# A change to a kernel

A Trainium2 kernel in Tile for eight cores. Each change is traced through the code before it is run; then its result is given, and at the end why.

## The inputs

From the reference program:

~~~python
D_MODEL = 1024
BATCH = 1
SEQ = 2048
DEPTH = 1
GRID_W = 64
D_MIX = 1024
EPS = 1e-6
HG_HEADS = 4
HG_DK = 128
HG_DV = 128
HG_KW = HG_HEADS * HG_DK
HG_VW = HG_HEADS * HG_DV
CHUNK = 64
ATT_HEADS = 8
ATT_KV_HEADS = 2
ATT_DH = 64
ATT_GROUP = ATT_HEADS // ATT_KV_HEADS
ATT_QW = ATT_HEADS * ATT_DH
ATT_KVW = ATT_KV_HEADS * ATT_DH
ROPE_THETA = 10000.0
Q_BLOCK = 128
D_IN = 2 * HG_KW + HG_KW + 2 * HG_VW + ATT_QW + 2 * ATT_KVW
D_FF = -(-8 * D_MODEL // (3 * 256)) * 256
kernel_name = "hybrid_hgrn2_axial_gqa_encoder"
_drawn_inputs = setup_float32
def setup_float32(seed: int = 0) -> dict:
    key = jax.random.key(0)
    ks = jax.random.split(key, 16)
    f32 = jnp.float32
    gain = lambda k, shape: 1.0 + 0.02 * jax.random.normal(k, shape, f32)
    return {
        "x": jax.random.normal(ks[0], (BATCH, SEQ, D_MODEL), f32),
        "norm1_w": gain(ks[1], (DEPTH, D_MODEL)),
        "w_in": jax.random.normal(ks[2], (DEPTH, D_MODEL, D_IN), f32) * D_MODEL ** -0.5,
        "lb_logits": 0.5 * jax.random.normal(ks[3], (2, DEPTH + 1, HG_KW), f32),
        "hg_norm_w": gain(ks[4], (DEPTH, HG_DV)),
        "q_norm_w": gain(ks[5], (DEPTH, ATT_DH)),
        "k_norm_w": gain(ks[6], (DEPTH, ATT_DH)),
        "att_norm_w": gain(ks[7], (DEPTH, ATT_QW)),
        "w_out": jax.random.normal(ks[8], (DEPTH, D_MIX, D_MODEL), f32) * D_MIX ** -0.5,
        "norm2_w": gain(ks[9], (DEPTH, D_MODEL)),
        "w_gate_up": jax.random.normal(ks[10], (DEPTH, D_MODEL, 2 * D_FF), f32) * D_MODEL ** -0.5,
        "w_down": jax.random.normal(ks[11], (DEPTH, D_FF, D_MODEL), f32) * D_FF ** -0.5,
        "final_norm_w": gain(ks[12], (D_MODEL,)),
    }
def setup_float32(seed=0):
    import zlib
    import numpy as np
    out = dict(_drawn_inputs(seed))
    spreads = {}
    factors = {'lb_logits': 3.491,
     'hg_norm_w': 7.853,
     'q_norm_w': 4.456,
     'k_norm_w': 4.398,
     'att_norm_w': 4.717,
     'norm2_w': 4.733,
     'final_norm_w': 2.893}
    for name, (base, spread) in spreads.items():
        noise = np.random.default_rng([zlib.crc32(name.encode()), seed]).standard_normal(out[name].shape)
        drawn = base * np.exp(spread * noise) if base else spread * noise
        out[name] = jnp.asarray(drawn.astype(out[name].dtype))
    for name, factor in factors.items():
        out[name] = (out[name] * factor).astype(out[name].dtype)
    return out
def setup_inputs():
    return {k: jnp.asarray(v).astype(jnp.bfloat16) for k, v in setup_float32(0).items()}
~~~

## The kernel

This version passes the check below.

~~~python
import numpy as np
import concourse.bass as bass
from concourse.libnrt import TRN2_NUM_CORES_PER_NODE, PhysicalAddress
from concourse.replica_groups import get_dma_mask_from_physical, logical_to_physical_core_id
from concourse import mybir
from concourse.kernels.custom_comms.mesh import tile_mesh_allgather_device, tile_mesh_alltoall_device
ACT = mybir.ActivationFunctionType
ALU = mybir.AluOpType
AX = mybir.AxisListType
F32 = mybir.dt.float32
BF = mybir.dt.bfloat16
U8 = mybir.dt.uint8
GROUPS = [list(range(8))]
ROW = ("core_a", "core_b", "hbm")
EPS = 1e-6
def input_shard_spec():
    return {"x": (None, ROW, None)}
def _rope_table():
    t = np.arange(2048)
    freqs = 10000.0 ** (-np.arange(0, 32, 2, dtype=np.float32) / np.float32(32))
    row = (t // 64).astype(np.float32)
    col = (t % 64).astype(np.float32)
    ang = np.concatenate([row[:, None] * freqs, col[:, None] * freqs], axis=-1).astype(np.float32)
    return np.concatenate([np.cos(ang), np.sin(ang)], axis=-1).astype(np.float32)
def _masks():
    s = np.arange(128)[:, None]
    t = np.arange(128)[None, :]
    return np.concatenate([s <= t, s >= t], axis=1).astype(np.uint8)
def kernel(tc, ins, outs):
    nc = tc.nc
    out = outs[0][0]
    x_in = ins["x"][0]
    w_in = ins["w_in"][0].rearrange("(k p) c -> p k c", p=128)
    w_out = ins["w_out"][0].rearrange("(k p) c -> p k c", p=128)
    w_gu = ins["w_gate_up"][0].rearrange("(k p) c -> p k c", p=128)
    w_dn = ins["w_down"][0].rearrange("(k p) c -> p k c", p=128)
    rope_dram = nc.inline_tensor(_rope_table(), name="rope_tab")
    mask_dram = nc.inline_tensor(_masks(), name="mask_tab")
    ident_dram = nc.inline_tensor(np.eye(128, dtype=np.float32).astype(mybir.dt.np(BF)) if hasattr(mybir.dt, "np") else _bf_eye(), name="ident_tab")
    pid = nc.sync.partition_id()
    V, S, G, T, D = nc.vector, nc.scalar, nc.gpsimd, nc.tensor, nc.sync
    def bc(ap, shape):
        return ap.to_broadcast(shape)
    from contextlib import ExitStack
    with ExitStack() as st:
        P = st.enter_context(tc.sbuf_pool(name="persist", bufs=1))
        W = st.enter_context(tc.sbuf_pool(name="wts", bufs=1))
        R = st.enter_context(tc.sbuf_pool(name="rot", bufs=2))
        PS = st.enter_context(tc.psum_pool(name="ps", bufs=2))
        eps_t = P.tile([128, 1], F32, name="eps_t")
        V.memset(eps_t[:], EPS)
        warm = P.tile([128, 1], F32, name="warm")
        S.activation(warm[:], eps_t[:], ACT.Tanh)
        x_sb = P.tile([128, 2, 1024], BF, name="x_sb")
        for t in range(2):
            D.dma_start(out=x_sb[:, t, :], in_=x_in[t * 128:(t + 1) * 128, :])
        n1b = P.tile([128, 1024], BF, name="n1b", tag="bw", bufs=1)
        D.dma_start(out=n1b[:], in_=ins["norm1_w"][0].partition_broadcast(128))
        ident = P.tile([128, 128], BF, name="ident")
        D.dma_start(out=ident[:], in_=ident_dram[:, :])
        prow = P.tile([64, 128], BF, name="prow")
        G.memset(prow[:], 0.0)
        D1 = dict(tag="u8", bufs=11)
        D2 = dict(tag="d2", bufs=11)
        wkv = W.tile([128, 8, 256], BF, name="wkv", **D2)
        D.dma_start(out=wkv[:], in_=w_in[:, :, 3072:3328])
        wsec = {}
        def load_sec(name, c0):
            w = W.tile([128, 8, 512], BF, name="w_" + name, **D1)
            D.dma_start(out=w[:], in_=w_in[:, :, c0:c0 + 512])
            wsec[name] = w
        qkw = P.tile([128, 2, 64], BF, name="qkw")
        D.dma_start(out=qkw[:, 0, :], in_=ins["q_norm_w"][0].partition_broadcast(128))
        D.dma_start(out=qkw[:, 1, :], in_=ins["k_norm_w"][0].partition_broadcast(128))
        rope = P.tile([128, 2, 64], F32, name="rope")
        D.dma_start(out=rope[:], in_=rope_dram[bass.ds(pid * 256, 256), :].rearrange("(t p) c -> p t c", p=128))
        load_sec("ff", 512)
        load_sec("fb", 1024)
        D.dma_start(out=prow[13:29, :], in_=ins["lb_logits"].rearrange("d l (h p) -> (d l h) p", p=128))
        D.dma_start(out=prow[8:12, :], in_=ins["att_norm_w"][0].rearrange("(k p) -> k p", p=128))
        D.dma_start(out=prow[12:13, :], in_=ins["hg_norm_w"][:, :])
        D.dma_start(out=prow[29:37, :], in_=ins["norm2_w"][0].rearrange("(k p) -> k p", p=128))
        load_sec("aq", 2560)
        load_sec("uq", 0)
        load_sec("ug", 2048)
        load_sec("ui", 1536)
        mask = P.tile([128, 2, 128], U8, name="mask")
        D.dma_start(out=mask[:], in_=mask_dram[:, :].rearrange("p (d t) -> p d t", d=2))
        vr = W.tile([128, 2, 1024], BF, name="vr", **D2)
        vi = vr[:, 0, :].rearrange("p (t f) -> p t f", t=2)
        rmask = vr[:, 1, :]
        mS = W.tile([128, 2, 2, 4, 128], BF, name="mS", **D2)
        ones = P.tile([128, 128], BF, name="ones")
        G.memset(ones[:], 1.0)
        nhalf = P.tile([128, 16], F32, name="nhalf")
        G.memset(nhalf[:], -0.5)
        G.memset(mS[:], 0.0)
        G.memset(rmask, 1.0)
        G.memset(rmask.rearrange("p (c t) -> p c t", t=64)[:, :, 0:1], 0.0)
        def rstd_of(dst, ss, n, inv):
            G.tensor_scalar(out=dst, in0=ss, scalar1=inv, scalar2=EPS, op0=ALU.mult, op1=ALU.add)
            G.tensor_tensor(out=dst, in0=dst, in1=nhalf[:, 0:n], op=ALU.pow)
        hT = W.tile([128, 8, 256], BF, name="hT", **D2)
        for t in range(2):
            h = R.tile([128, 1024], BF, name="h", tag="hrow")
            ss = R.tile([128, 1], F32, name="ss1", tag="ss1")
            S.activation(h[:], x_sb[:, t, :], ACT.Square, accum_out=ss[:])
            rs = R.tile([128, 1], F32, name="rs1", tag="rs1")
            rstd_of(rs[:], ss[:], 1, 1.0 / 1024)
            for hf in (slice(0, 512), slice(512, 1024)):
                hlast = V.scalar_tensor_tensor(out=h[:, hf], in0=x_sb[:, t, hf], scalar=rs[:], in1=n1b[:, hf], op0=ALU.mult, op1=ALU.mult)
            hp = PS.tile([128, 8, 128], BF, name="hp", tag="mm")
            for k in range(8):
                T.transpose(hp[:, k, :], h[:, k * 128:(k + 1) * 128], ident[:])
            V.tensor_copy(out=hT[:, 0:4, t * 128:(t + 1) * 128], in_=hp[:, 0:4])
            S.copy(out=hT[:, 4:8, t * 128:(t + 1) * 128], in_=hp[:, 4:8])
        with tc.issue_after(hlast.ins):
            qka = R.tile([128, 2, 64], F32, name="qka", tag="jb", bufs=1)
            V.scalar_tensor_tensor(out=qka[:], in0=qkw[:], scalar=-1.0, in1=qkw[:], op0=ALU.mult, op1=ALU.max)
            qkm = P.tile([128, 2], F32, name="qkm")
            V.tensor_reduce(out=qkm[:], in_=qka[:], op=ALU.max, axis=AX.X)
            shift = P.tile([128, 1], F32, name="shift")
            V.scalar_tensor_tensor(out=shift[:], in0=qkm[:, 0:1], scalar=-4.0, in1=qkm[:, 1:2], op0=ALU.mult, op1=ALU.mult)
            rt = P.tile([128, 2, 2, 4, 32], F32, name="rt")
            for qk in range(2):
                wv = qkw[:, qk, :].rearrange("p (j e) -> p j e", e=2)
                for t in range(2):
                    for kind, (cs, e) in enumerate([(0, 0), (1, 1), (1, 0), (0, 1)]):
                        sc = 0.125 if qk == 0 else 1.0
                        V.scalar_tensor_tensor(out=rt[:, t, qk, kind, :], in0=rope[:, t, cs * 32:cs * 32 + 32], scalar=sc,
                                               in1=wv[:, :, e], op0=ALU.mult, op1=ALU.mult)
        def rope_norm(ps_ap, nh, t, qk, dst_view):
            sqx = W.tile([128, 2, 8, 64], F32, name="sqx", **D2)
            sq = sqx[:, 0]
            S.activation(sq[:, 0:nh, :], ps_ap, ACT.Square)
            ssq = R.tile([128, 8], F32, name="ssq", tag="ssq")
            V.tensor_reduce(out=ssq[:, 0:nh], in_=sq[:, 0:nh, :], op=ALU.add, axis=AX.X)
            rq = R.tile([128, 8], F32, name="rq", tag="rq")
            rstd_of(rq[:, 0:nh], ssq[:, 0:nh], nh, 1.0 / 64)
            xn = sqx[:, 1]
            V.tensor_tensor(out=xn[:, 0:nh, :], in0=ps_ap, in1=bc(rq[:, 0:nh].unsqueeze(2), [128, nh, 64]), op=ALU.mult)
            xv = xn[:, 0:nh, :].rearrange("p h (j e) -> p h j e", e=2)
            tmp = W.tile([128, 4, 8, 32], F32, name="ropetmp", **D2)
            for kind, e in enumerate([0, 1, 0, 1]):
                eng = V if kind < 2 else G
                eng.tensor_tensor(out=tmp[:, kind, 0:nh, :], in0=xv[:, :, :, e],
                                  in1=bc(rt[:, t, qk, kind, :].unsqueeze(1), [128, nh, 32]), op=ALU.mult)
            V.tensor_tensor(out=dst_view[:, :, 0:32], in0=tmp[:, 0, 0:nh, :], in1=tmp[:, 1, 0:nh, :], op=ALU.subtract)
            G.tensor_tensor(out=dst_view[:, :, 32:64], in0=tmp[:, 2, 0:nh, :], in1=tmp[:, 3, 0:nh, :], op=ALU.add)
        kvp = P.tile([128, 772], BF, name="kvp")
        KV = P.tile([128, 8, 772], BF, name="KV")
        vview = kvp[:, 512:772].rearrange("p (t v d) -> p t v d", t=2, v=2)
        G.memset(vview[:, :, :, 64:65], 1.0)
        EG = mybir.EngineType
        man = ExitStack()
        man.enter_context(tc.manual_schedule(engines={EG.PE}))
        kv_ps = PS.tile([128, 2, 256], F32, name="kv_ps", tag="mm")
        for t in range(2):
            for k in range(8):
                T.matmul(kv_ps[:, t, :], lhsT=hT[:, k, t * 128:(t + 1) * 128], rhs=wkv[:, k, :], start=(k == 0), stop=(k == 7))
        def proj_T(name, use):
            ps = PS.tile([128, 4, 256], F32, name="pT_" + name, tag="st")
            for h in range(4):
                for k in range(8):
                    T.matmul(ps[:, h, :], lhsT=wsec[name][:, k, h * 128:(h + 1) * 128], rhs=hT[:, k, :],
                             start=(k == 0), stop=(k == 7))
            for h in (1, 3):
                use(slice((h - 1) * 256, (h + 1) * 256), ps[:, h - 1:h + 1, :].rearrange("p h t -> p (h t)"))
        tg = W.tile([128, 2, 1024], F32, name="tg", **D1)
        gg = W.tile([128, 2, 1032], F32, name="gg", **D1)
        bb = W.tile([128, 2, 1024], F32, name="bb", **D1)
        EE = W.tile([128, 4, 1024], BF, name="EE", **D1)
        qk3 = W.tile([128, 4, 1024], BF, name="qk3", **D1)
        G.memset(gg[:, :, 0:8], 0.0)
        def silu_of(idx):
            svt = W.tile([128, 1024], F32, name="sv", **D2)
            def use(cs, ps):
                sv = svt[:, cs]
                with tc.issue_after(lns[-1].ins):
                    tanhs.append(S.activation(sv, ps, ACT.Tanh, scale=0.5))
                V.scalar_tensor_tensor(out=qk3[:, idx, cs], in0=sv, scalar=1.0, in1=ps, op0=ALU.add, op1=ALU.mult)
            return use
        last = []
        tanhs = []
        def gate_of(d):
            def use(cs, ps):
                last.append(S.activation(tg[:, d, cs], ps, ACT.Tanh, scale=0.5))
            return use
        kzs = []
        for t in range(2):
            ps = kv_ps[:, t, :]
            S.copy(out=vview[:, t, :, 0:64], in_=ps[:, 128:256].rearrange("p (v d) -> p v d", v=2))
            kn = R.tile([128, 2, 64], F32, name="kn", tag="kn", bufs=1)
            rope_norm(ps[:, 0:128].rearrange("p (v d) -> p v d", v=2), 2, t, 1, kn[:])
            kz = R.tile([128, 2, 128], BF, name="kz", tag="kz")
            for v in range(2):
                hi, lo = (slice(0, 64), slice(64, 128)) if v == 0 else (slice(64, 128), slice(0, 64))
                V.tensor_copy(out=kz[:, v, hi], in_=kn[:, v, :])
                V.tensor_tensor(out=kz[:, v, lo], in0=kn[:, v, :], in1=kz[:, v, hi], op=ALU.subtract)
                G.memset(kz[:, v, lo.start:lo.start + 1], 1.0)
            kzs.append(kz)
        pT_ps = PS.tile([128, 64], BF, name="pT_ps", tag="mm")
        T.transpose(pT_ps[:, 0:64], prow[0:64, :], ident[0:64, 0:64])
        pT = P.tile([128, 37], F32, name="pT")
        V.tensor_copy(out=pT[:], in_=pT_ps[:, 0:37])
        n2w = pT[:, 29:37]
        attw = pT[:, 8:12]
        hgw_half = P.tile([128, 1], F32, name="hgw_half")
        V.tensor_scalar(out=hgw_half[:], in0=pT[:, 12:13], scalar1=0.5, scalar2=None, op0=ALU.mult)
        lbv = pT[:, 13:29].rearrange("p (d l h) -> p d l h", d=2, l=2)
        lth = P.tile([128, 2, 4], F32, name="lth")
        V.tensor_tensor(out=lth[:], in0=lbv[:, :, 0, :], in1=lbv[:, :, 1, :], op=ALU.subtract)
        S.activation(lth[:], lth[:], ACT.Tanh, scale=0.5)
        Ac = P.tile([128, 2, 4], F32, name="Ac")
        Bc = P.tile([128, 2, 4], F32, name="Bc")
        nAc = P.tile([128, 2, 4], F32, name="nAc")
        V.tensor_scalar(out=Ac[:], in0=lth[:], scalar1=-0.25, scalar2=0.25, op0=ALU.mult, op1=ALU.add)
        V.tensor_scalar(out=Bc[:], in0=lth[:], scalar1=0.25, scalar2=0.75, op0=ALU.mult, op1=ALU.add)
        V.tensor_scalar(out=nAc[:], in0=lth[:], scalar1=0.25, scalar2=-0.25, op0=ALU.mult, op1=ALU.add)
        proj_T("ff", gate_of(0))
        proj_T("fb", gate_of(1))
        lns = []
        for d in range(2):
            for h in range(4):
                hs = slice(h * 256, (h + 1) * 256)
                with tc.issue_after(last[-1].ins):
                    lns.append(S.activation(gg[:, d, 8 + h * 256:8 + (h + 1) * 256], tg[:, d, hs], ACT.Ln,
                                            bias=Bc[:, d, h:h + 1], scale=Ac[:, d, h:h + 1]))
                G.tensor_scalar(out=qk3[:, 1 + d, hs], in0=tg[:, d, hs], scalar1=nAc[:, d, h:h + 1],
                                scalar2=Ac[:, d, h:h + 1], op0=ALU.mult, op1=ALU.add)
        for t in range(2):
            kT_ps = PS.tile([128, 2, 128], BF, name="kT_ps", tag="mm")
            for v in range(2):
                T.transpose(kT_ps[:, v, :], kzs[t][:, v, :], ident[:])
            kv_done = S.copy(out=kvp[:, 0:512].rearrange("p (v c) -> p v c", v=2)[:, :, t * 128:(t + 1) * 128], in_=kT_ps[:])
        with tc.collective(replica_groups=GROUPS, shared_outs=[KV[:]], sems=1) as cc:
            inc = cc.remote_dma_broadcast_einops(KV[:], kvp[:], remote_sem=cc.sems[0], repeat="R p f -> S p R f")
            kv_sent = cc.last_trigger
            cc.wait_inc(cc.sems[0], inc, acquire=[KV[:]])
        def after(dma, inst):
            tc.add_manual_dep(dma.ins, inst.ins.name, mybir.DependencyInfo(mybir.DependencyClass.Sync, mybir.DependencyReason.DATA),
                              reason="weights behind the exchange")
        q_ps = []
        for t in range(2):
            ps = PS.tile([128, 512], F32, name="q_ps", tag="pv" if t == 0 else "mm")
            for k in range(8):
                T.matmul(ps[:], lhsT=hT[:, k, t * 128:(t + 1) * 128], rhs=wsec["aq"][:, k, :], start=(k == 0), stop=(k == 7))
            q_ps.append(ps)
        qz = {}
        qzA = P.tile([128, 2, 2, 4, 128], BF, name="qzA")
        qns = []
        def q_rows(t):
            qn = W.tile([128, 8, 2, 64], BF, name="qn", **D2)
            rope_norm(q_ps[t][:].rearrange("p (h d) -> p h d", d=64), 8, t, 0, qn[:, :, 0, :])
            with tc.issue_after(kv_sent.ins):
                G.tensor_copy(out=qn[:, :, 1, :], in_=qn[:, :, 0, :])
                G.memset(qn[:, 0:4, 1, 0:1], 0.0)
                G.memset(qn[:, 4:8, 0, 0:1], 0.0)
            qns.append(qn)
        q_rows(0)
        q1s = R.tile([128, 512], F32, name="q1s", tag="hrow")
        S.copy(out=q1s[:], in_=q_ps[1][:])
        q_ps[1] = q1s
        def q_T(t):
            for v in range(2):
                qT_ps = PS.tile([128, 4, 128], BF, name="qT_ps", tag="mm" if t == 0 else "pv")
                for g in range(4):
                    T.transpose(qT_ps[:, g, :], qns[t][:, v * 4 + g, :, :].rearrange("p v d -> p (v d)"), ident[:])
                z = qzA[:, t, v]
                V.tensor_copy(out=z, in_=qT_ps[:])
                qz[t, v] = z
        qin = W.tile([128, 2, 1024], BF, name="qin", **D2)
        kin = W.tile([128, 2, 1024], BF, name="kin", **D2)
        qx = W.tile([128, 2, 1024], BF, name="qx", **D2)
        kE = W.tile([128, 2, 1024], BF, name="kE", **D2)
        kp = W.tile([128, 2, 1024], BF, name="kp", **D2)
        qs = W.tile([128, 2, 512], BF, name="qs", **D2)
        V.tensor_tensor_scan(out=bb[:, 0, :], data0=rmask, data1=gg[:, 0, 8:1032], initial=0.0, op0=ALU.mult, op1=ALU.add)
        V.tensor_tensor_scan(out=bb[:, 1, :], data0=gg[:, 1, 7:1031], data1=rmask, initial=0.0, op0=ALU.add, op1=ALU.mult)
        b4 = bb[:].rearrange("p d (h c t) -> p d h c t", h=4, c=4)
        g4 = gg[:, 1, 8:1032].rearrange("p (h c t) -> p h c t", h=4, c=4)
        ref = P.tile([128, 2, 4, 4], F32, name="ref")
        tot = P.tile([128, 2, 4, 4], F32, name="tot")
        dif = P.tile([128, 2, 4, 4], F32, name="dif")
        V.tensor_copy(out=ref[:, 0], in_=b4[:, 0, :, :, 31])
        V.tensor_copy(out=tot[:, 0], in_=b4[:, 0, :, :, 63])
        V.tensor_copy(out=ref[:, 1], in_=b4[:, 1, :, :, 32])
        V.tensor_tensor(out=tot[:, 1], in0=b4[:, 1, :, :, 63], in1=g4[:, :, :, 63], op=ALU.add)
        for d in range(2):
            bv = bb[:, d, :].rearrange("p (hc t) -> p hc t", t=64)
            V.tensor_tensor(out=bv, in0=bv, in1=bc(ref[:, d].rearrange("p h c -> p (h c)").unsqueeze(2), [128, 16, 64]),
                            op=ALU.subtract)
            S.activation(EE[:, 2 * d + 1, :], bb[:, d, :], ACT.Exp, scale=(-1.0 if d == 0 else 1.0))
        V.tensor_tensor(out=dif[:], in0=tot[:], in1=ref[:], op=ALU.subtract)
        sca = P.tile([128, 2, 2, 4, 4], F32, name="sca")
        scb = P.tile([128, 2, 4, 6], F32, name="scb")
        V.memset(scb[:], 0.0)
        pairs = P.tile([128, 2, 4, 4], F32, name="pairs")
        G.memset(pairs[:], 0.0)
        for d in range(2):
            fi, se, t2 = d, 1 - d, 1 - d
            lr = (dif if d == 0 else ref)[:, d].rearrange("p h (t i) -> p h t i", i=2)
            br = (ref if d == 0 else dif)[:, d].rearrange("p h (t i) -> p h t i", i=2)
            to = tot[:, d].rearrange("p h (t i) -> p h t i", i=2)
            kEl = sca[:, 0, d].rearrange("p h (t i) -> p h t i", i=2)
            qxl = sca[:, 1, d].rearrange("p h (t i) -> p h t i", i=2)
            V.tensor_tensor(out=kEl[:, :, :, fi], in0=lr[:, :, :, fi], in1=to[:, :, :, se], op=ALU.add)
            V.tensor_copy(out=kEl[:, :, :, se], in_=lr[:, :, :, se])
            G.tensor_tensor(out=pairs[:, d].rearrange("p h (t i) -> p h t i", i=2)[:, :, :, fi], in0=lr[:, :, :, fi], in1=br[:, :, :, se], op=ALU.add)
            G.tensor_copy(out=qxl[:, :, :, fi], in_=br[:, :, :, fi])
            G.tensor_tensor(out=qxl[:, :, :, se], in0=br[:, :, :, se], in1=to[:, :, :, fi], op=ALU.add)
            G.tensor_copy(out=scb[:, d, :, 2:4], in_=qxl[:, :, t2, :])
            G.tensor_tensor(out=scb[:, d, :, 4:5], in0=to[:, :, t2, 0:1], in1=to[:, :, t2, 1:2], op=ALU.add)
            G.tensor_tensor(out=scb[:, d, :, 5:6], in0=to[:, :, 1 - t2, 0:1], in1=to[:, :, 1 - t2, 1:2], op=ALU.add)
            G.tensor_tensor(out=qxl[:, :, t2, :], in0=qxl[:, :, t2, :], in1=bc(scb[:, d, :, 5:6], [128, 4, 2]), op=ALU.add)
            G.tensor_tensor(out=scb[:, d, :, 5:6], in0=scb[:, d, :, 4:5], in1=scb[:, d, :, 5:6], op=ALU.add)
        for i in range(2):
            S.activation(sca[:, i], sca[:, i], ACT.Exp)
        S.activation(scb[:], scb[:], ACT.Exp)
        S.activation(pairs[:], pairs[:], ACT.Exp)
        kEs = []
        def ck(ap):
            return ap.rearrange("p (hc t) -> p hc t", t=64)
        def per_chunk(ap):
            return bc(ap.rearrange("p h c -> p (h c)").unsqueeze(2), [128, 16, 64])
        for d in range(2):
            V.tensor_tensor(out=kin[:, d, :], in0=qk3[:, 1 + d, :], in1=EE[:, 2 * d + 1, :], op=ALU.mult)
            kE_ = (V if d == 0 else G).tensor_tensor(out=ck(kE[:, d, :]), in0=ck(kin[:, d, :]), in1=per_chunk(sca[:, 0, d]), op=ALU.mult)
            kEs.append(kE_)
        proj_T("uq", silu_of(0))
        proj_T("ug", silu_of(3))
        for t in range(2):
            ps = PS.tile([128, 512], F32, name="i_ps", tag="pv")
            for k in range(8):
                T.matmul(ps[:], lhsT=hT[:, k, t * 128:(t + 1) * 128], rhs=wsec["ui"][:, k, :], start=(k == 0), stop=(k == 7))
            S.copy(out=vi[:, t, :], in_=ps[:])
        q_T(0)
        man.close()
        kT = W.tile([128, 2, 2, 4, 128], BF, name="kT", **D2)
        for d in range(2):
            S.activation(EE[:, 2 * d, :], bb[:, d, :], ACT.Exp, scale=(1.0 if d == 0 else -1.0))
            for t in range(2):
                ps = PS.tile([128, 4, 128], BF, name="kinT", tag="pv")
                for h in range(4):
                    T.transpose(ps[:, h, :], kE[:, d, h * 256 + t * 128:h * 256 + (t + 1) * 128], ident[:])
                (S.copy if d == 0 else V.tensor_copy)(out=kT[:, d, t], in_=ps[:])
        T0b = W.tile([128, 2, 4, 128], BF, name="T0b", **D2)
        snd = W.tile([128, 8, 66], F32, name="snd", **D2)
        rcx = W.tile([128, 10, 66], F32, name="rcx", **D2)
        snd4 = snd[:].bitcast(BF)[:, :, 0:128].rearrange("p (h f) (d v) -> p d h f v", f=2, d=2)
        sndd = snd[:, :, 64:66].rearrange("p (h f) d -> p d h f", f=2)
        oS = W.tile([128, 1024], F32, name="oS", **D2)
        for d in range(2):
            ct = []
            for t in (d, 1 - d):
                ps = PS.tile([128, 4, 128], F32, name="ctr", tag="pv")
                for h in range(4):
                    T.matmul(ps[:, h, :], lhsT=kT[:, d, t, h, :], rhs=vi[:, t, h * 128:(h + 1) * 128],
                             start=(h == 0), stop=True, skip_group_check=True)
                ct.append(ps)
            V.tensor_copy(out=T0b[:, d], in_=ct[0][:])
            cs = oS[:, d * 512:(d + 1) * 512].rearrange("p (h v) -> p h v", h=4)
            V.tensor_tensor(out=cs, in0=T0b[:, d], in1=bc(scb[:, d, :, 4:5], [128, 4, 128]), op=ALU.mult)
            V.tensor_tensor(out=snd4[:, d], in0=ct[1][:].rearrange("p h (f v) -> p h f v", f=2),
                            in1=cs.rearrange("p h (f v) -> p h f v", f=2), op=ALU.add)
            V.tensor_copy(out=sndd[:, d], in_=bc(scb[:, d, :, 5:6], [128, 4, 2]))
        tile_mesh_alltoall_device(tc, rcx[:, 1:9, :], snd[:], replica_groups=GROUPS)
        for d in range(2):
            fi, se, t2 = d, 1 - d, 1 - d
            V.tensor_tensor(out=qin[:, d, :], in0=qk3[:, 0, :], in1=EE[:, 2 * d, :], op=ALU.mult)
            qv_ = qin[:, d, :].rearrange("p (h t i s) -> p h t i s", t=2, i=2, s=64)
            G.tensor_tensor(out=ck(kp[:, d, :]), in0=ck(kin[:, d, :]), in1=per_chunk(pairs[:, d]), op=ALU.mult)
            for t in range(2):
                ps = PS.tile([128, 4, 128], F32, name="sc_ps", tag="pv")
                for i, kk in ((fi, kin), (se, kp)):
                    for h in range(4):
                        T.matmul(ps[:, h, i * 64:i * 64 + 64], lhsT=kk[:, d, h * 256 + t * 128:h * 256 + (t + 1) * 128],
                                 rhs=qv_[:, h, t, i, :], start=True, stop=True)
                V.copy_predicated(out=mS[:, d, t], mask=bc(mask[:, d, :].unsqueeze(1), [128, 4, 128]), data=ps[:])
        with tc.issue_after(kEs[1].ins):
            q_rows(1)
        for d in range(2):
            t2 = 1 - d
            qv_ = qin[:, d, :].rearrange("p (h t i s) -> p h t i s", t=2, i=2, s=64)
            for i in range(2):
                G.tensor_tensor(out=qs[:, d, :].rearrange("p (h i s) -> p h i s", i=2, s=64)[:, :, i, :], in0=qv_[:, :, t2, i, :],
                                in1=bc(scb[:, d, :, 2 + i:3 + i], [128, 4, 64]), op=ALU.mult)
        def intra():
            for hp_ in range(2):
                oT = PS.tile([128, 2, 256], F32, name="oT", tag="pv")
                first = True
                for i in range(2):
                    h = hp_ * 2 + i
                    for d in range(2):
                        t2 = 1 - d
                        for t in range(2):
                            T.matmul(oT[:, i, t * 128:(t + 1) * 128], lhsT=vi[:, t, h * 128:(h + 1) * 128], rhs=mS[:, d, t, h, :],
                                     start=first, stop=False, skip_group_check=True)
                            first = False
                        T.matmul(oT[:, i, t2 * 128:t2 * 128 + 128], lhsT=T0b[:, d, h, :], rhs=qs[:, d, h * 128:(h + 1) * 128],
                                 start=False, stop=(d == 1), skip_group_check=True)
                    if i == 0:
                        yield
                V.tensor_copy(out=oS[:, hp_ * 512:hp_ * 512 + 512], in_=oT[:].rearrange("p h t -> p (h t)"))
                yield
        for d in range(2):
            G.tensor_tensor(out=ck(qx[:, d, :]), in0=ck(qin[:, d, :]), in1=per_chunk(sca[:, 1, d]), op=ALU.mult)
        pvS = [P.tile([128, 2, 4, 65], F32, name=f"pvS{t}") for t in range(2)]
        def pass2(t, bias, tag):
            pv = []
            pts = {}
            def scores(kt):
                s, hh = kt // 2, kt % 2
                sp = PS.tile([128, 2, 512], F32, name="sT", tag="st")
                for v in range(2):
                    T.matmul(sp[:, v], lhsT=KV[:, s, v * 256 + hh * 128:v * 256 + (hh + 1) * 128],
                             rhs=qz[t, v].rearrange("p g q -> p (g q)"), start=True, stop=True)
                pt = R.tile([128, 2, 4, 128], BF, name="pt", tag="pt", bufs=4)
                S.activation(pt[:].rearrange("p v g q -> p (v g q)"), sp[:].rearrange("p v f -> p (v f)"), ACT.Exp, bias=bias)
                pts[kt] = pt
            def values(kt):
                s, hh = kt // 2, kt % 2
                if kt == 0:
                    pv.extend(PS.tile([128, 4, 65], F32, name="pv", tag=tag) for _ in range(2))
                for v in range(2):
                    for g in range(4):
                        T.matmul(pv[v][:, g, :], lhsT=pts[kt][:, v, g, :],
                                 rhs=KV[:, s, 512 + hh * 130 + v * 65:512 + hh * 130 + (v + 1) * 65],
                                 start=(kt == 0 and g == 0), stop=(kt == 15), skip_group_check=True)
            scores(0)
            yield
            scores(1)
            yield
            for kt in range(2, 16):
                scores(kt)
                values(kt - 2)
                yield
            values(14)
            yield
            values(15)
            for v in range(2):
                V.tensor_copy(out=pvS[t][:, v], in_=pv[v][:])
        def redo():
            q0 = qzA[:, 0]
            acc = pvS[0]
            kvs = R.tile([128, 1024], BF, name="kvs", tag="hrow")
            mxr = R.tile([128, 2, 4], F32, name="mxr", tag="mx")
            m1 = R.tile([128, 2, 4], F32, name="m1", tag="mx")
            nm = R.tile([128, 2, 4], BF, name="nm", tag="nm", bufs=1)
            with tc.For_i(0, 2, 1) as t:
                V.tensor_copy(out=qzA[:, 0:1], in_=qzA[:, bass.ds(t, 1)])
                V.memset(mxr[:], -3e38)
                with tc.For_i(0, 8, 1) as s:
                    V.tensor_copy(out=kvs[:, 0:772].unsqueeze(1), in_=KV[:, bass.ds(s, 1), :])
                    for v in range(2):
                        s1 = PS.tile([128, 2, 512], F32, name="s1", tag="st")
                        s1v = s1[:].rearrange("p a (b k) -> p (a b) k", b=2)
                        for g in range(4):
                            T.matmul(s1v[:, g], lhsT=q0[:, v, g, :], rhs=kvs[:, v * 256:v * 256 + 256], start=True, stop=True)
                        V.tensor_reduce(out=m1[:, v], in_=s1v, op=ALU.max, axis=AX.X)
                    V.tensor_tensor(out=mxr[:], in0=mxr[:], in1=m1[:], op=ALU.max)
                V.tensor_scalar(out=nm[:], in0=mxr[:], scalar1=-1.0, scalar2=None, op0=ALU.mult)
                for v in range(2):
                    mp = PS.tile([128, 4, 128], F32, name="mp", tag="pv")
                    for g in range(4):
                        T.matmul(mp[:, g, :], lhsT=bc(nm[:, v, g:g + 1], [128, 128]), rhs=ident[:], start=True, stop=True)
                    r = 64 if v == 0 else 0
                    S.copy(out=qzA[r:r + 1, 0, v], in_=mp[r:r + 1, :, :])
                V.memset(acc[:], 0.0)
                with tc.For_i(0, 8, 1) as s:
                    V.tensor_copy(out=kvs[:, 0:772].unsqueeze(1), in_=KV[:, bass.ds(s, 1), :])
                    pv = [PS.tile([128, 4, 65], F32, name="pv", tag="pv") for _ in range(2)]
                    for hh in range(2):
                        sp = PS.tile([128, 2, 512], F32, name="sT", tag="st")
                        for v in range(2):
                            T.matmul(sp[:, v], lhsT=kvs[:, v * 256 + hh * 128:v * 256 + (hh + 1) * 128],
                                     rhs=q0[:, v].rearrange("p g q -> p (g q)"), start=True, stop=True)
                        pt = R.tile([128, 2, 4, 128], BF, name="pt", tag="pt", bufs=4)
                        S.activation(pt[:].rearrange("p v g q -> p (v g q)"), sp[:].rearrange("p v f -> p (v f)"), ACT.Exp)
                        for v in range(2):
                            for g in range(4):
                                T.matmul(pv[v][:, g, :], lhsT=pt[:, v, g, :],
                                         rhs=kvs[:, 512 + hh * 130 + v * 65:512 + hh * 130 + (v + 1) * 65],
                                         start=(hh == 0 and g == 0), stop=(hh == 1), skip_group_check=True)
                    for v in range(2):
                        V.tensor_tensor(out=acc[:, v], in0=acc[:, v], in1=pv[v][:], op=ALU.add)
                run(att_out(0, mixT[:, bass.ds(t, 1), 4:8, :]))
        def safe():
            ok = R.tile([128, 2, 8], BF, name="ok", tag="ok", bufs=1)
            le = R.tile([128, 2, 8], BF, name="le", tag="le", bufs=1)
            for t in range(2):
                l = pvS[t][:].rearrange("p v g d -> p (v g) d")[:, :, 64]
                V.tensor_scalar(out=le[:, t], in0=l, scalar1=1e30, scalar2=None, op0=ALU.is_le)
                V.scalar_tensor_tensor(out=ok[:, t], in0=l, scalar=1e-30, in1=le[:, t], op0=ALU.is_ge, op1=ALU.mult)
            cnt = PS.tile([1, 16], F32, name="cnt", tag="pv")
            T.matmul(cnt[:], lhsT=ones[:, 0:1], rhs=ok[:].rearrange("p t h -> p (t h)"), start=True, stop=True)
            low = R.tile([1, 1], F32, name="low", tag="low", bufs=1)
            V.tensor_reduce(out=low[:], in_=cnt[:], op=ALU.min, axis=AX.X)
            flag = R.tile([1, 1], mybir.dt.int32, name="flag", tag="flag", bufs=1)
            V.tensor_scalar(out=flag[:], in0=low[:], scalar1=127.5, scalar2=None, op0=ALU.is_gt)
            return flag
        def att_out(t, to=None):
            pv = [pvS[t][:, v] for v in range(2)]
            rl = R.tile([128, 2, 4, 1], F32, name="rl", tag="rl")
            for v in range(2):
                V.reciprocal(out=rl[:, v], in_=pv[v][:, :, 64:65])
                V.tensor_tensor(out=pv[v][:, :, 0:64], in0=pv[v][:, :, 0:64], in1=bc(rl[:, v], [128, 4, 64]), op=ALU.mult)
            of = pvS[t][:].rearrange("p v g d -> p (v g) d")[:, :, 0:64]
            jk = R.tile([128, 8, 64], BF, name="jk", tag="jb", bufs=1)
            ss = R.tile([128, 1], F32, name="ssa", tag="ssa")
            V.scalar_tensor_tensor(out=jk[:], in0=of, scalar=1.0, in1=of, op0=ALU.mult, op1=ALU.mult, accum_out=ss[:])
            rs = R.tile([128, 1], F32, name="rsa", tag="rsa")
            rstd_of(rs[:], ss[:], 1, 1.0 / 512)
            yield
            ob = R.tile([128, 512], BF, name="ob", tag="ob", bufs=1)
            V.tensor_scalar(out=ob[:].rearrange("p (h d) -> p h d", d=64), in0=of, scalar1=rs[:], scalar2=None, op0=ALU.mult)
            yield
            yield
            ps = PS.tile([128, 4, 128], BF, name="oTp", tag="pv")
            for j in range(4):
                T.transpose(ps[:, j, :], ob[:, j * 128:(j + 1) * 128], ident[:])
            V.tensor_tensor(out=mixT[:, t:t + 1, 4:8, :] if to is None else to, in0=ps[:].unsqueeze(1), in1=bc(attw.unsqueeze(2), [128, 4, 128]).unsqueeze(1), op=ALU.mult)
            yield
        def run(*streams):
            live = list(streams)
            while live:
                for g in list(live):
                    if next(g, live) is live:
                        live.remove(g)
        p2 = pass2(0, shift[:], "mm")
        for _ in range(9):
            next(p2)
        rcb = rcx[:].bitcast(BF)
        stb = W.tile([128, 8, 2, 64], BF, name="stb", **D2)
        st32 = W.tile([128, 2, 8, 64], F32, name="st32", **D2)
        man = ExitStack()
        man.enter_context(tc.manual_schedule(engines={EG.DVE, EG.PE, EG.Activation}))
        if True:
            V.memset(st32[:, 0, 0, :], 0.0)
            V.memset(st32[:, 1, 7, :], 0.0)
            for i in range(7):
                r = 7 - i
                V.scalar_tensor_tensor(out=st32[:, 0, i + 1, :], in0=st32[:, 0, i, :], scalar=rcx[:, i + 1, 64:65],
                                       in1=rcb[:, i + 1, 0:64], op0=ALU.mult, op1=ALU.add)
                V.scalar_tensor_tensor(out=st32[:, 1, r - 1, :], in0=st32[:, 1, r, :], scalar=rcx[:, r + 1, 65:66],
                                       in1=rcb[:, r + 1, 64:128], op0=ALU.mult, op1=ALU.add)
            V.tensor_copy(out=stb[:], in_=st32[:].rearrange("p d r v -> p r d v"))
        Sst = W.tile([128, 8, 2, 64], BF, name="Sst", **D2)
        if True:
            tile_mesh_alltoall_device(tc, Sst[:].rearrange("p r d v -> p r (d v)"), stb[:].rearrange("p r d v -> p r (d v)"),
                                      replica_groups=GROUPS)
        Sv = W.tile([128, 2, 4, 128], BF, name="Sv", **D2)
        mixT = P.tile([128, 2, 8, 128], BF, name="mixT")
        oF = W.tile([128, 1024], F32, name="oF", **D2)
        osq = W.tile([128, 1024], BF, name="osq", **D2)
        hgw_q = P.tile([128, 1], F32, name="hgw_q")
        V.tensor_scalar(out=hgw_q[:], in0=hgw_half[:], scalar1=0.5, scalar2=None, op0=ALU.mult)
        arrived = []
        def hg_out():
            arrived.append(V.tensor_copy(out=Sv[:, 0].rearrange("p h (f v) -> p h f v", f=2),
                          in_=Sst[:, :, 0, :].rearrange("p (h f) v -> p h f v", f=2)))
            G.tensor_copy(out=Sv[:, 1].rearrange("p h (f v) -> p h f v", f=2),
                          in_=Sst[:, :, 1, :].rearrange("p (h f) v -> p h f v", f=2))
            yield
            cs2 = [slice(0, 512), slice(512, 1024)]
            oX = [PS.tile([128, 2, 256], F32, name="oX", tag="pv") for _ in range(2)]
            for hp_ in range(2):
                for i in range(2):
                    h = hp_ * 2 + i
                    for d in range(2):
                        T.matmul(oX[hp_][:, i, :], lhsT=Sv[:, d, h], rhs=qx[:, d, h * 256:(h + 1) * 256], start=(d == 0), stop=(d == 1))
            yield
            for hp_ in range(2):
                V.tensor_tensor(out=oF[:, cs2[hp_]], in0=oX[hp_][:].rearrange("p h t -> p (h t)"), in1=oS[:, cs2[hp_]], op=ALU.add)
            for hp_ in range(2):
                V.scalar_tensor_tensor(out=osq[:, cs2[hp_]], in0=oF[:, cs2[hp_]], scalar=0.25 / 128, in1=oF[:, cs2[hp_]], op0=ALU.mult, op1=ALU.mult)
            yield
            ssp = PS.tile([128, 8], F32, name="ssp", tag="pv")
            for j in range(8):
                T.matmul(ssp[:, j:j + 1], lhsT=osq[:, j * 128:(j + 1) * 128], rhs=ones[:, 0:1], start=(j == 0), stop=(j == 7), skip_group_check=True)
            ssh = R.tile([128, 8], F32, name="ssh", tag="ssq")
            V.tensor_copy(out=ssh[:], in_=ssp[:])
            G.tensor_scalar(out=ssh[:], in0=ssh[:], scalar1=EPS, scalar2=None, op0=ALU.add)
            rsh = R.tile([128, 8], BF, name="rsh", tag="rsh", bufs=1)
            G.tensor_tensor(out=rsh[:], in0=ssh[:], in1=nhalf[:, 0:8], op=ALU.pow)
            yield
            for hp_ in range(2):
                V.scalar_tensor_tensor(out=oF[:, cs2[hp_]], in0=oF[:, cs2[hp_]], scalar=hgw_q[:], in1=qk3[:, 3, cs2[hp_]], op0=ALU.mult, op1=ALU.mult)
            yield
            for hp_ in range(2):
                rn = PS.tile([128, 4, 128], F32, name="rn", tag="pv")
                for j in range(4):
                    T.matmul(rn[:, j, :], lhsT=bc(rsh[:, hp_ * 4 + j:hp_ * 4 + j + 1], [128, 128]), rhs=ident[:], start=True, stop=True)
                V.tensor_tensor(out=mixT[:, :, 2 * hp_:2 * hp_ + 2, :].rearrange("p t h s -> p h t s"),
                                in0=oF[:, cs2[hp_]].rearrange("p (h t s) -> p h t s", h=2, t=2),
                                in1=rn[:].rearrange("p (h t) s -> p h t s", t=2), op=ALU.mult)
            yield
        fnw = P.tile([128, 1024], BF, name="fnw", tag="bw", bufs=1)
        D.dma_start(out=fnw[:], in_=ins["final_norm_w"][:].partition_broadcast(128))
        wo = []
        for half in range(2):
            w = W.tile([128, 8, 512], BF, name="wo", **D1)
            after(D.dma_start(out=w[:], in_=w_out[:, :, half * 512:(half + 1) * 512]), kv_done)
            wo.append(w)
        gu = {}
        def load_gu(c, behind=None):
            w = W.tile([128, 8, 2, 256], BF, name="gu", **D1)
            for j in range(2):
                dma = D.dma_start(out=w[:, :, j, :], in_=w_gu[:, :, j * 2816 + c * 256:j * 2816 + (c + 1) * 256])
                if behind is not None:
                    after(dma, behind)
            gu[c] = w
        for c in range(4):
            load_gu(c)
        x1 = {}
        h2T = {}
        h2rows = {}
        for t in range(2):
            x1[t] = P.tile([128, 1024], F32, name=f"x1_{t}")
            h2T[t] = P.tile([128, 8, 128], BF, name=f"h2T_{t}")
        def outproj(t, tag):
            x1t = x1[t]
            h = R.tile([128, 1024], BF, name="h2", tag="hrow")
            ss2 = R.tile([128, 2], F32, name="ss2", tag="ssf")
            for half in range(2):
                hs = slice(half * 512, (half + 1) * 512)
                ps = PS.tile([128, 512], F32, name="op", tag=tag)
                for k in range(8):
                    T.matmul(ps[:], lhsT=mixT[:, t, k, :], rhs=wo[half][:, k, :], start=(k == 0), stop=(k == 7))
                    if k % 4 == 3:
                        yield
                V.tensor_tensor(out=x1t[:, hs], in0=ps[:], in1=x_sb[:, t, hs], op=ALU.add)
                V.scalar_tensor_tensor(out=h[:, hs], in0=x1t[:, hs], scalar=1.0, in1=x1t[:, hs], op0=ALU.mult, op1=ALU.mult, accum_out=ss2[:, half:half + 1])
            ss = R.tile([128, 1], F32, name="ss2s", tag="ss1")
            V.tensor_tensor(out=ss[:], in0=ss2[:, 0:1], in1=ss2[:, 1:2], op=ALU.add)
            rs = R.tile([128, 1], F32, name="rs2", tag="rs1")
            rstd_of(rs[:], ss[:], 1, 1.0 / 1024)
            yield
            V.tensor_scalar(out=h[:], in0=x1t[:], scalar1=rs[:], scalar2=None, op0=ALU.mult)
            h2rows[t] = h
            yield
        def h2_T(t, tag):
            h = h2rows[t]
            hp = PS.tile([128, 8, 128], BF, name="h2p", tag=tag)
            for k in range(8):
                T.transpose(hp[:, k, :], h[:, k * 128:(k + 1) * 128], ident[:])
            for ks in (slice(0, 4), slice(4, 8)):
                V.tensor_tensor(out=h2T[t][:, ks], in0=hp[:, ks], in1=bc(n2w[:, ks].unsqueeze(2), [128, 4, 128]), op=ALU.mult)
        acts = {}
        fall = {}
        def gate_up(t, chunks):
            if t not in acts:
                acts[t] = R.tile([128, 22, 128], BF, name="act", tag="act", bufs=1)
            for c in chunks:
                gu_act(t, c, gu_mm(t, c, PS.tile([128, 2, 2, 128], F32, name="gu_ps", tag="mm" if c % 2 == 1 - t and (t == 1 or c > 1) or (t == 0 and c == 2) else "pv")))
        def gu_mm(t, c, ps, js=(0, 1)):
            for j in js:
                for f in range(2):
                    for k in range(8):
                        T.matmul(ps[:, j, f, :], lhsT=gu[c][:, k, j, f * 128:(f + 1) * 128], rhs=h2T[t][:, k, :],
                                 start=(k == 0), stop=(k == 7))
            return ps
        def gu_rows(c):
            ps = PS.tile([128, 512], F32, name="gu_row", tag="mm")
            for k in range(8):
                T.matmul(ps[:].rearrange("p (j f) -> p j f", j=2), lhsT=h2T[0][:, k, :], rhs=gu[c][:, k], start=(k == 0), stop=(k == 7))
            th = R.tile([128, 256], F32, name="th", tag="th")
            S.activation(th[:], ps[:, 0:256], ACT.Tanh, scale=0.5)
            sg = R.tile([128, 256], F32, name="sg", tag="sg")
            V.scalar_tensor_tensor(out=sg[:], in0=th[:], scalar=1.0, in1=ps[:, 0:256], op0=ALU.add, op1=ALU.mult)
            ar = R.tile([128, 256], BF, name="ar", tag="ob", bufs=1)
            V.tensor_tensor(out=ar[:], in0=sg[:], in1=ps[:, 256:512], op=ALU.mult)
            tp = PS.tile([128, 2, 128], BF, name="tp", tag="pv")
            for f in range(2):
                T.transpose(tp[:, f, :], ar[:, f * 128:(f + 1) * 128], ident[:])
            V.tensor_copy(out=acts[0][:, 2 * c:2 * c + 2, :], in_=tp[:])
        def gu_act(t, c, ps):
            th = R.tile([128, 2, 128], F32, name="th", tag="th")
            S.activation(th[:], ps[:, 0], ACT.Tanh, scale=0.5)
            sg = R.tile([128, 2, 128], F32, name="sg", tag="sg")
            V.scalar_tensor_tensor(out=sg[:], in0=th[:], scalar=1.0, in1=ps[:, 0], op0=ALU.add, op1=ALU.mult)
            V.tensor_tensor(out=acts[t][:, 2 * c:2 * c + 2, :], in0=sg[:], in1=ps[:, 1], op=ALU.mult)
        def down(t, between=None):
            act = acts[t]
            x2 = x1[t]
            ss2 = R.tile([128, 3], F32, name="ssf", tag="ssf3", bufs=1)
            parts = [slice(0, 512), slice(512, 1024)] if t == 0 else [slice(0, 512), slice(512, 896), slice(896, 1024)]
            fin = R.tile([128, 1024], BF, name="fin", tag="hrow")
            ss = R.tile([128, 1], F32, name="ss3", tag="ss1")
            for n, hs in enumerate(parts):
                w = hs.stop - hs.start
                ps = PS.tile([128, 512], F32, name="dn_ps", tag="mm")
                for i in range(22):
                    f = (i + 4 * t) % 22
                    T.matmul(ps[:, 0:w], lhsT=act[:, f, :], rhs=dn[f // 2][:, f % 2, hs], start=(i == 0), stop=(i == 21))
                if n == 0 and between:
                    between()
                V.scalar_tensor_tensor(out=x2[:, hs], in0=ps[:, 0:w], scalar=0.5, in1=x1[t][:, hs], op0=ALU.mult, op1=ALU.add)
                junk = R.tile([128, 512], BF, name="junk3", tag="jb", bufs=1)
                S.activation(junk[:, 0:w], x2[:, hs], ACT.Square, accum_out=ss2[:, n:n + 1])
                if n < len(parts) - 1:
                    G.tensor_scalar(out=ss[:], in0=ss2[:, n:n + 1], scalar1=1.0 / 1024, scalar2=EPS if n == 0 else ss[:], op0=ALU.mult, op1=ALU.add)
                if t == 1 and n == 0:
                    V.tensor_tensor(out=x2[:, hs], in0=x2[:, hs], in1=fnw[:, hs], op=ALU.mult)
            ov = out.rearrange("(r t p) f -> t p r f", t=2, p=128)
            fall[t] = [W.tile([128, 8, 512], BF, name="fall", **D1) for _ in range(2)]
            rs = R.tile([128, 1], F32, name="rs3", tag="rs1")
            last_ = len(parts) - 1
            G.tensor_scalar(out=rs[:], in0=ss2[:, last_:last_ + 1], scalar1=1.0 / 1024, scalar2=ss[:], op0=ALU.mult, op1=ALU.add)
            G.tensor_tensor(out=rs[:], in0=rs[:], in1=nhalf[:, 0:1], op=ALU.pow)
            with tc.collective(replica_groups=GROUPS, shared_outs=[f[:] for f in fall[t]], sems=2 + t) as cc:
                if t == 0:
                    for half, hs in enumerate(parts):
                        V.scalar_tensor_tensor(out=fin[:, hs], in0=x2[:, hs], scalar=rs[:], in1=fnw[:, hs], op0=ALU.mult, op1=ALU.mult)
                        cc.remote_dma_broadcast_einops(fall[t][half][:], fin[:, hs], remote_sem=cc.sems[half], repeat="R p f -> S p R f")
                    for half in range(2):
                        cc.wait_inc(cc.sems[half], 16, acquire=[fall[t][half][:]])
                else:
                    V.scalar_tensor_tensor(out=fin[:, 512:1024], in0=x2[:, 512:1024], scalar=rs[:], in1=fnw[:, 512:1024], op0=ALU.mult, op1=ALU.mult)
                    sends = [(slice(0, 256), fall[t][0][:, :, 0:256]), (slice(256, 512), fall[t][0][:, :, 256:512]),
                             (slice(512, 1024), fall[t][1][:])]
                    for hs, _ in sends[0:2]:
                        S.activation(fin[:, hs], x2[:, hs], ACT.Copy, scale=rs[:])
                    for arm in tc.SwitchCoreId([mybir.EngineType.Pool, mybir.EngineType.SP], n=TRN2_NUM_CORES_PER_NODE):
                        rank = arm.logical % 8
                        chip = [PhysicalAddress.from_phys(logical_to_physical_core_id(arm.logical - rank + r, arm.node_id_4)) for r in range(8)]
                        masks = [get_dma_mask_from_physical(c.phys, chip[0].phys) for c in chip]
                        for n, (hs, to) in enumerate(sends):
                            cc.remote_dma(to[:, rank], fin[:, hs], remote_sem=cc.sems[n], pid=chip[0].pnc,
                                          routing_id=chip[0].rid, dma_engine_mask=masks[rank])
                        if rank == 0:
                            for n, (hs, to) in enumerate(sends):
                                cc.wait_inc(cc.sems[n], sum(m.bit_count() for m in masks), acquire=[to])
                                D.dma_start(out=ov[t][:, :, hs], in_=to)
            if t == 0:
                for half in range(2):
                    D.dma_start(out=ov[t][:, :, half * 512:(half + 1) * 512], in_=fall[t][half][:])
        hg = hg_out()
        p2b = pass2(1, shift[:], "mm")
        def both():
            for _ in range(7):
                next(p2)
                yield
            next(p2b)
            next(p2)
            yield
            next(p2b)
            next(p2, None)
            yield
            yield from p2b
        def middle():
            q_T(1)
            yield from intra()
            ao = att_out(0)
            for i in range(6):
                if i >= 4:
                    next(ao)
                next(hg)
                yield
            yield from ao
            yield from outproj(0, "pv")
            yield
            h2_T(0, "pv")
            yield
            yield
            yield
            gu0.append(PS.tile([128, 2, 2, 128], F32, name="gu_ps", tag="pv"))
            for j in range(2):
                gu_mm(0, 0, gu0[0], (j,))
                yield
        gu0 = []
        run(both(), middle())
        flag = safe()
        man.close()
        for c in range(4, 11):
            load_gu(c, arrived[0] if c < 9 else None)
        dn = []
        for c in range(11):
            w = W.tile([128, 2, 1024], BF, name="dn", **D2)
            D.dma_start(out=w[:], in_=w_dn[:, 2 * c:2 * c + 2, :])
            dn.append(w)
        ao = att_out(1)
        next(ao)
        next(ao)
        engines = mybir.ALL_ENGINES
        ok = nc.values_load(flag[:], engines=engines, min_val=0, max_val=1)
        gate_up(0, [])
        gu_act(0, 0, gu0[0])
        gate_up(0, [1])
        run(ao)
        gate_up(0, [2])
        gu3 = gu_mm(0, 3, PS.tile([128, 2, 2, 128], F32, name="gu_ps", tag="mm"))
        with tc.If(ok == 0, preferred_fallthrough_block=True):
            redo()
            run(outproj(0, "pv"))
            h2_T(0, "pv")
            for c in range(3):
                gu_rows(c)
            gu_mm(0, 3, gu3)
        gu_act(0, 3, gu3)
        run(outproj(1, "pv"))
        gate_up(0, range(4, 11))
        down(0, lambda: h2_T(1, "pv"))
        load_gu(0)
        load_gu(1)
        gate_up(1, [2, 3, 4, 5, 6, 7, 8, 9, 10, 0, 1])
        down(1)
def _bf_eye():
    import ml_dtypes
    return np.eye(128).astype(ml_dtypes.bfloat16)
~~~

## The check

Each version is built for the chip and then run in the instruction-level simulator with its race detector on. The run must end, and the outputs must be finite and agree with the reference within bounds. A version can fail by a data race, a semaphore race, a deadlock, NaN or inf, wrong values, a read of memory that it has not written, or a refusal by the build. The simulator fills memory that was never written with NaN and refuses most reads of bytes that still belong to an earlier tile. Tile gives a tile its slot at its first write; tiles of one tag take their slots in the order in which the code first writes them, while other ready work may be reordered; a deadlock over slots is found when the kernel is built. The race detector takes semaphore waits and drains, with what follows from them, as order. Queue order serves between TensorE's matmuls and transposes, except in the row-tile case below; on another engine it does not order a compute instruction's write after an earlier compute instruction's read, whatever the distance. It also counts as data races, when nothing orders them, two engines on one PSUM bank and 32-partition quadrant, reads included; two matmuls from different row tiles of one tiling mode into one bank and quadrant; and two Pool instructions in which different Q7 cores both read or both write the same 16 partitions, the cores being counted from each operand's start partition. A wait on an engine's compute instruction covers its earlier compute instructions. Most reads of SBUF or PSUM bytes last written under another tensor's name are refused, padding included.

## Change 1, to the kernel above

~~~diff
--- before.py
+++ after.py
@@ -377,8 +377,6 @@
                         T.matmul(ps[:, h, i * 64:i * 64 + 64], lhsT=kk[:, d, h * 256 + t * 128:h * 256 + (t + 1) * 128],
                                  rhs=qv_[:, h, t, i, :], start=True, stop=True)
                 V.copy_predicated(out=mS[:, d, t], mask=bc(mask[:, d, :].unsqueeze(1), [128, 4, 128]), data=ps[:])
-        with tc.issue_after(kEs[1].ins):
-            q_rows(1)
         for d in range(2):
             t2 = 1 - d
             qv_ = qin[:, d, :].rearrange("p (h t i s) -> p h t i s", t=2, i=2, s=64)
@@ -405,6 +403,8 @@
                 yield
         for d in range(2):
             G.tensor_tensor(out=ck(qx[:, d, :]), in0=ck(qin[:, d, :]), in1=per_chunk(sca[:, 1, d]), op=ALU.mult)
+        with tc.issue_after(kEs[1].ins):
+            q_rows(1)
         pvS = [P.tile([128, 2, 4, 65], F32, name=f"pvS{t}") for t in range(2)]
         def pass2(t, bias, tag):
             pv = []
@@ -749,10 +749,11 @@
             yield
             yield from p2b
         def middle():
-            q_T(1)
             yield from intra()
             ao = att_out(0)
             for i in range(6):
+                if i == 2:
+                    q_T(1)
                 if i >= 4:
                     next(ao)
                 next(hg)
~~~

### Trace

1. The hunks, in order.
 - Hunk 1 removes `q_rows(1)` under `issue_after(kEs[1].ins)` from before the `qs` loop. It touches `q1s` and the D2 tiles `sqx`, `ropetmp`, `qn`.
 - Hunk 2 puts the same two lines after the `qx` loop. The D2 first writes of `qs` and `qx` now precede those three tiles.
 - Hunk 3 removes `q_T(1)` from the head of `middle()`. It touches two `qT_ps` tiles of PSUM tag "pv" and writes `qzA[:, 1]` and `qz[1, v]`.
 - Hunk 4 puts `q_T(1)` into the six-trip loop at `i == 2`, before that trip's `next(hg)`.

2. Hunks 1 and 2: are names and bytes still in place? `q_rows(1)` reads `q_ps[1]`, which is `q1s`, copied long before, and `rt`, `nhalf`. `qns.append(qn)` still runs during straight-line tracing, before `run(both(), middle())`, so `qns[1]` exists. `kv_sent` and `kEs` exist too. Engines and shapes of the operands are unchanged.

3. Is D2 (11 slots) short in the new order? When `sqx`, `ropetmp`, `qn` are first written, the long-lived tiles are `vr`, `mS`, `T0b`, `oS`, `rcx`, `qs`, `qx`: seven, plus three makes ten. `snd`, `kin`, `kp`, `qin`, `kT` end through the all-to-all, score matmuls, `qs`/`qx` products and `ctr` matmuls, all earlier in the code. Afterwards `sqx` and `ropetmp` end. With `qn` kept, `stb`, `st32`, `Sst` give 8 + 3 = 11. `Sv` can follow once `rcx` or `st32` ends. No shortage shows there.

4. Hunk 3: does `pass2(1)` find `qz[1, v]` in time? `run` advances `both` first, then `middle`, each round. `both` uses `next(p2)` in rounds 1 to 7 and first calls `next(p2b)` in round 8, whose `scores(0)` reads `qz[1, 0]`. `middle` spends rounds 1 to 4 in `intra()` (two yields per `hp_`), round 5 at `i = 0`, round 6 at `i = 1`, round 7 at `i = 2`. So `q_T(1)` is traced in round 7, one round before its reader. No missing key or unwritten read arises.

5. Hunk 4: which "pv" slots are held at `i == 2`? The pool is `tc.psum_pool(name="ps", bufs=2)`, so "pv" has two slots. At `i = 0`, `next(hg)` traces the `Sv` copies. At `i = 1` it traces `oX = [PS.tile([128, 2, 256], F32, name="oX", tag="pv") for _ in range(2)]` and all eight matmuls, then yields. Both slots now hold `oX[0]` and `oX[1]`. `pass2` uses tag "mm" for its `pv` tiles and "st" for scores, so it neither adds nor frees a slot here.

6. Who releases them? The only readers are `V.tensor_tensor(out=oF[:, cs2[hp_]], in0=oX[hp_][:]...` for `hp_` 0 and 1, traced at the third `next(hg)`. In the changed trip 2, `q_T(1)` comes first: for `v = 0`, four transposes into a "pv" `qT_ps`, then `V.tensor_copy(out=z, in_=qT_ps[:])`; then `v = 1` likewise.

7. Could DVE run the `oF` reads ahead of the `z` copies and so break the hold? The block runs under `tc.manual_schedule(engines={EG.DVE, EG.PE, EG.Activation})`, entered before the `st32` loop and closed only after `flag = safe()`. By its name this fixes written order on DVE and PE; the builder's own lines are not printed. The Trainium skill's PSUM page says the VectorE queue is strict FIFO, so a fixed issue order is not undone on the engine either.

8. The cycle then reads: the first transpose into `qT_ps` needs a slot of `oX[0]`. That slot ends with the DVE add into `oF[:, 0:512]`. That add stands on DVE behind `tensor_copy` of `z` for `v = 0`. That copy waits for the transpose. The add into `oF[:, 512:1024]`, which ends the slot of `oX[1]`, stands behind that copy too, and no instruction but these two adds can release `oX[0]` or `oX[1]`.

9. In the old order the `qT_ps` tiles preceded `intra()`, whose `oT` tiles could take their slots after the two `z` copies, already issued on DVE. The next tile after `oX` was `ssp`, traced after both `oF` adds. So the cycle is new.

10. Ranking: data placement and key order close, D2 closes, and the "pv" cycle of step 8 holds on every schedule that keeps written order on DVE. The forecast is a deadlock over PSUM slots, found when the kernel is built.

Verdict before the run: it deadlocks (chance of passing: 4 in 100).

### Result

The version deadlocked.

~~~text
concourse.bass_interp.DeadlockException: Deadlock detected!
Tile qT_ps_1035 (needed by I-1036, InstMatmult from kernel.py::268) is waiting for a slot of tag 'pv' of pool 'ps' (bufs=2); all of that tag's slots are held by oX_1012, oX_1013.
Tile gu_1427 (needed by I-1428, InstDMACopy from kernel.py::609) is waiting for a slot of tag 'u8' of pool 'wts' (bufs=11); all of that tag's slots are held by gu_1415, gu_1418, gu_1421, gu_1424, gu_888, gu_891, gu_894, gu_897, qk3_243, wo_884, wo_886.
If the tiles on a line above must be live at the same time, raise bufs= for their tag or give some of them another tag.
Core 0, ins I-1037, InstMatmult from kernel.py::268 deadlocked waiting for instruction I-1036, InstMatmult from kernel.py::268 to start in instruction I-1037
Core 0, ins I-1038, InstMatmult from kernel.py::268 deadlocked waiting for instruction I-1037, InstMatmult from kernel.py::268 to start in instruction I-1038
Core 0, ins I-1040, InstTensorCopy from kernel.py::270 deadlocked waiting for instruction I-1037, InstMatmult from kernel.py::268 to complete in instruction I-1040
Core 0, ins I-1040, InstTensorCopy from kernel.py::270 deadlocked waiting for instruction I-1039, InstMatmult from kernel.py::268 to complete in instruction I-1040
Core 0, ins I-1040, InstTensorCopy from kernel.py::270 deadlocked waiting for instruction I-1038, InstMatmult 
~~~

## Why change 1 failed

Another version passed the same check. Against the failing version:

~~~diff
--- before.py
+++ after.py
@@ -752,7 +752,7 @@
             yield from intra()
             ao = att_out(0)
             for i in range(6):
-                if i == 2:
+                if i == 0:
                     q_T(1)
                 if i >= 4:
                     next(ao)
~~~

The build's message says `qT_ps_1035` waits for a slot of tag 'pv' with "bufs=2", both held by `oX_1012` and `oX_1013`.

In `middle()`, trip `i == 1` runs the step of `hg_out()` that makes the two `oX` tiles under tag="pv" and writes them with matmuls. Their only readers are the two `V.tensor_tensor(out=oF[:, cs2[hp_]], in0=oX[hp_]...` adds, traced by the third `next(hg)`. In trip `i == 2` the change writes `q_T(1)` before that call. So the transpose into `qT_ps` needs a slot that only an `oF` add releases. The add is written on DVE after `V.tensor_copy(out=z, in_=qT_ps[:])`, and the copy waits for the transposes, as the message's I-1040 lines show. That the add is held behind the copy by `manual_schedule` over DVE is likely; the printed part of the message does not list that add.

The rule, from the check and the message: same-tag tiles take slots in written order, and a slot stays held until its tile's last access is done, here its last reader.

With `if i == 0:`, `q_T(1)` precedes `oX`; its `z` copies are written before the `oX` matmuls and free both slots. That cures the cycle. The 'u8' line names a `gu` load later in the code; the version with `i == 0` passes without touching that tag.

On a chip. The build stops while the instructions are being ordered, so no program exists and nothing reaches a chip.

The trace in hindsight. Steps 5 to 8 decided it: both "pv" slots go to `oX` in trip 1, and their readers come after the `z` copies of trip 2. The message names the same tile, tag, count and holders.



Step 7 rested on the name of `manual_schedule`, whose code is not printed; the result agrees with fixed written order on DVE but does not print the blocked add. Step 3's D2 sum of ten and eleven was only sketched; the passing version, which keeps the moved `q_rows(1)`, settles that D2 suffices, and that `q_T(1)` after `intra()`, at `i == 0`, is in time for `pass2(1)`; it does not run step 4's round 7. The trace did not foresee the 'u8' line; it named no second fault.

To carry over. When a block that allocates PSUM tiles is moved among generator steps, list which tiles of its tag are live at the new place, and check that enough of the tag's `bufs` slots are free for the block, or are freed by last readers written before the moved block on the engine whose order is fixed.
